# A change to a kernel

A Trainium2 kernel in raw Bass. Each change is traced through the code before it is run; then its result is given, and at the end why.

## The inputs

From the reference program:

~~~python
D_MODEL = 1024
BATCH = 1
SEQ = 2048
DEPTH = 1
CHUNK = 64
MIX_WIDTH = D_MODEL
ATTN_WIDTH = MIX_WIDTH // 2
SGU_WIDTH = MIX_WIDTH - ATTN_WIDTH
HEAD_DIM = 64
N_HEADS = ATTN_WIDTH // HEAD_DIM
KV_HEADS = 2
GQA_GROUP = N_HEADS // KV_HEADS
WINDOW = 128
WINDOW_CHUNKS = WINDOW // CHUNK
ROPE_THETA = 10000.0
SGU_BLOCK = 128
SGU_GROUPS = 4
SGU_GROUP_DIM = SGU_WIDTH // SGU_GROUPS
Q_DIM = N_HEADS * HEAD_DIM
KV_DIM = KV_HEADS * HEAD_DIM
IN_DIM = Q_DIM + 2 * KV_DIM + 2 * SGU_WIDTH
D_FF = int(math.ceil((8 * D_MODEL / 3) / 256) * 256)
NORM_EPS = 1e-6
NEG_INF = -1e30
kernel_name = "hymba_swa_sink_gmlp_sandwich_block"
_drawn_inputs = setup_inputs
def setup_inputs(seed: int = 0) -> dict:
    key = jax.random.key(seed)
    ks = jax.random.split(key, 18)
    f32 = jnp.float32
    def gain(k, n):
        return 1.0 + 0.05 * jax.random.normal(k, (DEPTH, n), f32)
    return {
        "x": jax.random.normal(ks[0], (BATCH, SEQ, D_MODEL), f32),
        "norm_mix_pre": gain(ks[1], D_MODEL),
        "norm_mix_post": gain(ks[2], D_MODEL),
        "w_in": jax.random.normal(ks[3], (DEPTH, D_MODEL, IN_DIM), f32) * D_MODEL ** -0.5,
        "attn_sinks": 0.5 * jax.random.normal(ks[4], (DEPTH, N_HEADS), f32),
        "sgu_ln_g": gain(ks[5], SGU_WIDTH),
        "sgu_ln_b": 0.02 * jax.random.normal(ks[6], (DEPTH, SGU_WIDTH), f32),
        "sgu_w": jax.random.normal(ks[7], (DEPTH, SGU_GROUPS, SGU_BLOCK, SGU_BLOCK), f32) * SGU_BLOCK ** -0.5,
        "sgu_b": 1.0 + 0.1 * jax.random.normal(ks[8], (DEPTH, SGU_GROUPS, SGU_BLOCK), f32),
        "norm_out_attn": gain(ks[9], ATTN_WIDTH),
        "norm_out_sgu": gain(ks[10], SGU_WIDTH),
        "w_out": jax.random.normal(ks[11], (DEPTH, MIX_WIDTH, D_MODEL), f32) * MIX_WIDTH ** -0.5,
        "norm_ffn_pre": gain(ks[12], D_MODEL),
        "norm_ffn_post": gain(ks[13], D_MODEL),
        "w_gate": jax.random.normal(ks[14], (DEPTH, D_MODEL, D_FF), f32) * D_MODEL ** -0.5,
        "w_up": jax.random.normal(ks[15], (DEPTH, D_MODEL, D_FF), f32) * D_MODEL ** -0.5,
        "w_down": jax.random.normal(ks[16], (DEPTH, D_FF, D_MODEL), f32) * D_FF ** -0.5,
    }
def setup_inputs(seed=0):
    import zlib
    import numpy as np
    out = dict(_drawn_inputs(seed))
    spreads = {}
    factors = {'attn_sinks': 8.0, 'sgu_ln_g': 3.015, 'sgu_ln_b': 7.019}
    for name, (base, spread) in spreads.items():
        noise = np.random.default_rng([zlib.crc32(name.encode()), seed]).standard_normal(out[name].shape)
        drawn = base * np.exp(spread * noise) if base else spread * noise
        out[name] = __import__('jax').numpy.asarray(drawn.astype(out[name].dtype))
    for name, factor in factors.items():
        out[name] = (out[name] * factor).astype(out[name].dtype)
    return out
~~~

## The kernel

This version passes the check below. Parts that the changes do not touch are left out, as marked.

~~~python
import numpy as np
import concourse.bass as bass
from concourse import mybir
F32 = mybir.dt.float32
F32R = mybir.dt.float32r
BF16 = mybir.dt.bfloat16
ALU = mybir.AluOpType
ACT = mybir.ActivationFunctionType
AX_X = mybir.AxisListType.X
P = 128
SEQ, D = 2048, 1024
KD = D // P
# ... lines 13 to 16 left out
SW = 512
# ... lines 18 to 29 left out
HK = KD // 2
# ... lines 31 to 40 left out
def build_kernel(nc, x, x_q, w_uv, w_qkv, w_out, w_gu, w_dn, gain_in, gain_out, post_mix, pre_ffn,
# ... lines 42 to 52 left out
    wu_raw = [at(f"wu_raw{i}", kb + 8, [HK, SW]) for i, kb in enumerate(w_at)]
# ... lines 54 to 152 left out
    T0 = nc.alloc_psum_tensor("T0", [P, 512], F32)
    T1 = nc.alloc_psum_tensor("T1", [P, 512], F32)
    S = nc.alloc_psum_tensor("S", [P, 2, 512], F32)
    ZA = nc.alloc_psum_tensor("ZA", [P, 2, 512], F32)
    ZB = nc.alloc_psum_tensor("ZB", [P, 2, 512], F32)
    T = [T0, T1]
    M = [ZA, ZB]
    GU = [[T0[:, :], T1[:, :], ZA[:, 0, :], ZA[:, 1, :]], [ZB[:, 0, :], ZB[:, 1, :], S[:, 0, :], S[:, 1, :]]]
    DN = [T0[:, :], T1[:, :]]
    BANK = (0, 1, 2, 3, 0, 1, 3)
    QB = [ZA[:, 0, 0:ZQ], ZA[:, 1, 0:ZQ], ZB[:, 0, 0:ZQ], ZB[:, 1, 0:ZQ]]
# ... lines 164 to 174 left out
    w_sum, w_hi_done, w_split = sem("w_sum"), sem("w_hi_done"), sem("w_split")
    hl_out, norm_step = sem("hl_out"), sem("norm_step")
    ssx_done, msx_ready, rstdx_ready = sem("ssx_done"), sem("msx_ready"), sem("rstdx_ready")
    in_done, in_copied, u2_first, u3_first = sem("in_done"), sem("in_copied"), sem("u2_first"), sem("u3_first")
    v12_first, v21_first, v22_first = sem("v12_first"), sem("v21_first"), sem("v22_first")
    gel_done = sem("gel_done")
    rstdv_ready, vn_ready, g_full = sem("rstdv_ready"), sem("vn_ready"), sem("g_full")
    sB_done, ssmix_done, msmix_ready, rsmix_ready = sem("sB_done"), sem("ssmix_done"), sem("msmix_ready"), sem("rsmix_ready")
    mix_done, mixB_out = sem("mix_done"), pair("mixB_out")
    hl_in = pair("hl_in")
    z11_done = sem("z11_done")
    rope_mul, rot_done, v_done, k_done = sem("rope_mul"), sem("rot_done"), sem("v_done"), sem("k_done")
    q_full, k_full, qT_done = sem("q_full"), sem("k_full"), sem("qT_done")
    s_full = sem("s_full")
    soft_step, exp_done = sem("soft_step"), sem("exp_done")
    pT_full, pTa_done, pTv_done = sem("pT_full"), sem("pTa_done"), sem("pTv_done")
    rden_done, pv_done = sem("rden_done"), sem("pv_done")
    aO_done = sem("aO_done")
    mixA_out = pair("mixA_out")
    wout_in = [sem(f"wout_in{c}") for c in range(KD)]
    wout_hi_done, wout_split = sem("wout_hi_done"), sem("wout_split")
    mix_in, xres_in, x1_out, h2_out = pair("mix_in"), pair("xres_in"), pair("x1_out"), sem("h2_out")
    mixT_full, mixT_hi_done, mixT_split, mm2_full = sem("mixT_full"), sem("mixT_hi_done"), sem("mixT_split"), sem("mm2_full")
    ssm_done, msm_ready, rstdm_ready = sem("ssm_done"), sem("msm_ready"), sem("rstdm_ready")
    y_done, x1_done, ssy_done, msy_ready = sem("y_done"), sem("x1_done"), sem("ssy_done"), sem("msy_ready")
    rstdy_ready, h2n_done, h2T_full = sem("rstdy_ready"), sem("h2n_done"), sem("h2T_full")
    quarter_done, sums_done = sem("quarter_done"), sem("sums_done")
    s_in = [sem(f"s_in{i}") for i in range(7)]
    s_hi_done, s_split = sem("s_hi_done"), sem("s_split")
    t_in = pair("t_in")
    tsum_done, t_hi_done, t_split = sem("tsum_done"), sem("t_hi_done"), sem("t_split")
    prod_done, pcopy_done = sem("prod_done"), sem("pcopy_done")
    u2_done, u3_done = sem("u2_done"), sem("u3_done")
    v22_done, v12_done, v21_done = sem("v22_done"), sem("v12_done"), sem("v21_done")
    th_done, sil_done, act_done, act_sums, act_out = sem("th_done"), sem("sil_done"), sem("act_done"), sem("act_sums"), sem("act_out")
    tb_in, tb_sub_in = [sem(f"tb_in{i}") for i in range(4)], pair("tb_sub_in")
    tb_sum, tb_hi_done, tb_split = sem("tb_sum"), sem("tb_hi_done"), sem("tb_split")
    sb_in = pair("sb_in")
    sb_hi_done, sb_split = sem("sb_hi_done"), sem("sb_split")
    dn_done, y_added = sem("dn_done"), sem("y_added")
    ssf_done, msf_ready, rstdf_ready = sem("ssf_done"), sem("msf_ready"), sem("rstdf_ready")
    ssl_done, tail_done = sem("ssl_done"), sem("tail_done")
    yf_done, out_done, x1r_in, out_stored = sem("yf_done"), sem("out_done"), pair("x1r_in"), sem("out_stored")
    def rows(t):
        return bass.ds(t * P, P)
    def flat(ap):
# ... lines 221 to 226 stand in the diff
        t = final_tile(f)
        e.wait_ge(x1r_in[f % 2], 16 * (f // 2 + 1))
        e.wait_ge(yf_done, f + 1)
        e.tensor_tensor(y[:, t, :], y[:, t, :], x1r[f % 2][:, :], ALU.add).then_inc(out_done, 1)
    def weight_group(g):
        return g if g < NG else 2 * NG - 1 - g
    def over_groups(e, body):
        for b in range(NB):
            body(b * NG, b, True, False)
            with e.Fori(1, NG - 1) as g:
                body(b * NG + g, b, False, False)
            body(b * NG + NG - 1, b, False, True)
    block = nc.Block()
    with block:
        @block.sync
        def _(e):
            e.dma_start(gq[:, :], gain_in).then_inc(gains_in, 16)
            def load_xq(j):
                if j >= 2:
                    e.wait_ge(in_done, 7 * (j - 1))
                if j >= 3:
                    e.wait_ge(hl_out, 64 * (j - 2))
                e.dma_start(lb_raw[j % 2][:, 0:4, :], x_q[NP - 1 - j, :, :, :]).then_inc(xq_in[j % 2], 16)
            def load_xs(j):
                for par in range(2):
                    if j:
                        e.wait_ge(ssx_done, 2 * j)
                    e.dma_start(xs[par][:, :], x[rows(2 * (NP - 1 - j) + par), :]).then_inc(xs_in[par], 16)
            def store_hl(j, c):
                first, end = ((1, 4), (4, 8))[c]
                e.wait_ge(lsplit, 3 * j + (1, 3)[c])
                e.dma_start(hl_d[NP - 1 - j, :, 0, first - 1:end - 1, :],
                            lb_hi[j % 2][:, first - 1:end - 1, :].bitcast(F32)).then_inc(hl_out, 16)
                e.dma_start(hl_d[NP - 1 - j, :, 1, first - 1:end - 1, :],
                            lb_lo[j % 2][:, first:end, :].bitcast(F32)).then_inc(hl_out, 16)
            def store_mixB(j):
                for i, par in enumerate((1, 0)):
                    e.wait_ge(mix_done, 2 * j + i + 1)
                    e.dma_start(mix_d[rows(2 * (NP - 1 - j) + par), AW:D], sB[par][:, :]).then_inc(mixB_out[par], 16)
            e.dma_start(lb_raw[0][:, 0:2, :], x_q[NP - 1, :, 0:2, :]).then_inc(xq_half, 16)
            e.dma_start(wu_b11[:, 0:2, :], w_uv[2, :, 0:2, :]).then_inc(w_in_loaded[B11], 16)
            e.dma_start(wu_b11[:, 2:4, :], w_uv[2, :, 2:4, :]).then_inc(b11_rest, 16)
            e.dma_start(lb_raw[0][:, 2:4, :], x_q[NP - 1, :, 2:4, :]).then_inc(xq_in[0], 16)
            e.dma_start(wu_b12[:, 0:2, :], w_uv[0, :, 0:2, :]).then_inc(w_in_loaded[B12], 16)
# ... lines 271 to 299 left out
            e.wait_ge(in_done, 7 * (NP - 2) + 4)
# ... lines 301 to 303 left out
            e.wait_ge(in_done, 7 * (NP - 2) + 5)
# ... lines 305 to 315 left out
            def load_mix(k):
                if k < 2:
                    e.wait_ge(in_done, 7 * (2 * NP - 1))
# ... lines 319 to 325 left out
            def load_wout(c):
                if c >= 5:
                    e.wait_ge(wout_split, c - 2)
                elif c in (1, 2):
                    e.wait_ge(wout_split, c)
                e.dma_start(wout_raw[c][:, :], w_out[chunk(c), :]).then_inc(wout_in[c], 16)
            e.wait_ge(w_sum, 4 + 3)
            e.dma_start(cs[:, :, :], rope).then_inc(cs_in, 16)
            e.wait_ge(w_sum, 4 + 4)
# ... lines 335 to 337 left out
            e.wait_ge(w_sum, 4 + 4)
# ... lines 339 to 341 left out
            for j in range(NP - 1):
                if j + 2 < NP - 1:
                    e.wait_ge(in_done, 7 * (NP + j + 1))
# ... lines 345 to 619 left out
        def _(e):
# ... lines 621 to 635 left out
            def left_hi(j, c):
# ... lines 637 to 642 left out
                if 2 <= j < NP:
                    e.wait_ge(in_done, 7 * (j - 1))
# ... lines 645 to 647 left out
            def wu_hi_part(slot, src, ks=slice(0, HK)):
                e.activation(wu_hi[slot][:, ks, :], src[:, ks, :], ACT.Copy).then_inc(w_hi_done, 1)
# ... lines 650 to 658 left out
            def uv_copy(j, c):
                e.wait_ge(in_done, 7 * j + c + 1)
                if j > 1:
                    e.wait_ge((u2_first, v22_first)[c], j - 1)
                if j == 1:
                    e.wait_ge(w_sum, 1)
                e.activation((bp1, bp5)[c][:, :], GU[j % 2][c], ACT.Copy).then_inc(in_copied, 1)
            def squares_B(j, par):
                e.wait_ge(sB_done, 2 * j + 2 - par)
                if j and par:
                    e.wait_ge(rsmix_ready, j)
                e.activation(squaresB[par][:, :], sB[par][:, :], ACT.Square, accum_out=ssB[:, par:par + 1]).then_inc(ssmix_done, 1)
            def mean_B(j):
                e.wait_ge(ssmix_done, 2 * j + 2)
                e.activation(msB[:, :], ssB[:, :], ACT.Copy, scale=1.0 / SW, bias=EPS).then_inc(msmix_ready, 1)
            def mix_B(j):
                e.wait_ge(rsmix_ready, j + 1)
                for par in (1, 0):
                    e.activation(sB[par][:, :], sB[par][:, :], ACT.Copy, scale=rsB[:, par:par + 1]).then_inc(mix_done, 1)
            def gelu_v(j, par):
                r = rstdx[:, 2 * (NP - 1 - j) + par:2 * (NP - 1 - j) + par + 1]
                dst = (bv12, bv22)[par]
                if par:
                    e.wait_ge(rstdx_ready, j + 1)
                if j:
                    e.wait_ge((v12_first, v22_first)[par], j)
                    e.activation(dst[:, :], dst[:, :], ACT.Gelu, scale=r).then_inc(gel_done, 1)
                else:
                    e.wait_ge(in_done, 4 + par)
                    e.wait_ge(w_split, 2)
                    e.wait_ge(w_sum, 4)
                    e.activation(dst[:, :], GU[0][1 + par], ACT.Gelu, scale=r).then_inc(gel_done, 1)
            def gelu_u(j, par):
                r = rstdx[:, 2 * (NP - 1 - j) + par:2 * (NP - 1 - j) + par + 1]
                if j == 0:
                    e.wait_ge(in_done, 6 + par)
                    src = GU[0][3 * par]
                elif par:
                    e.wait_ge(v21_first, j)
                    src = bv21[:, :]
                else:
                    e.wait_ge(in_done, 7 * j + 5)
                    src = GU[j % 2][0]
                if j:
                    e.wait_ge(sB_done, 2 * j)
                e.activation(gu[par][:, :], src, ACT.Gelu, scale=r).then_inc(gel_done, 1)
            def wq_hi_part(i):
                e.wait_ge(in_done, 7 * (NP - 1) + i + 1)
                t = UP_PRODUCTS[i][1]
                if t < R3:
                    src = wq_in[t]
                    e.wait_ge(w_in_loaded[t], 32 if t != B11 else 32)
                else:
# ... lines 712 to 717 stand in the diff
            wu_hi_part(0, wu_b11, slice(0, 2))
            e.wait_ge(b11_rest, 16)
            wu_hi_part(0, wu_b11, slice(2, 4))
            first_hi(1)
            e.wait_ge(w_in_loaded[B12], 16)
            e.activation(wu_hi[6][:, 0:2, :], wu_b12[:, 0:2, :], ACT.Copy).then_inc(b12_hi, 1)
            e.wait_ge(b12_rest, 16)
            wu_hi_part(6, wu_b12, slice(2, 4))
            e.wait_ge(w_in_loaded[B22], 16)
            wu_hi_part(5, wu_b22)
            e.wait_ge(w_in_loaded[B21], 16)
            wu_hi_part(4, wu_b21)
            scale_xq(1)
            e.wait_ge(w_sum, 1)
            wu_hi_part(1, wu_raw[1])
            left_hi(1, 0)
            e.wait_ge(w_sum, 2)
            wu_hi_part(2, wu_raw[2])
# ... lines 736 to 752 stand in the diff
            gelu_v(1, 1)
            stats_x(2)
            left_hi(2, 2)
# ... lines 756 to 776 stand in the diff
                    left_hi(j + 1, 0)
                    if j == 2:
                        stats_x(j + 1)
                else:
                    wq_hi_part(1)
                    wq_hi_part(2)
                if ahead:
                    left_hi(j + 1, 1)
                squares_B(j - 1, 1)
                gelu_v(j, 1)
                if not ahead:
                    wq_hi_part(3)
                gelu_u(j, 0)
                squares_B(j - 1, 0)
                mean_B(j - 1)
                if ahead:
                    left_hi(j + 1, 2)
                else:
                    wq_hi_part(4)
                mix_B(j - 1)
                gelu_v(j, 0)
                if not ahead:
                    wq_hi_part(5)
                gelu_u(j, 1)
            def qkv_copy(p, c):
                e.wait_ge(in_done, 7 * (NP + p) + c + 1)
                e.wait_ge((u2_first, v22_first)[c], NQ + p)
                e.activation((ap1, ap5)[c][:, :], QB[c], ACT.Copy).then_inc(in_copied, 1)
            def upper_left(p):
                e.wait_ge(in_done, 7 * (NP + p) + 5)
                if p:
                    e.wait_ge(rope_mul, 6 * p - 3)
                else:
                    e.wait_ge(sB_done, TILES)
                e.activation(z[0][:, 0:ZQ], QB[0], ACT.Copy).then_inc(z11_done, 1)
            def values(k):
                par = k % 2
                e.wait_ge(v22_first if par else v12_first, NQ + k // 2 + 1)
                if k == 0:
                    e.wait_ge(pool_consts, 6)
                if k >= 2:
                    e.wait_ge(pv_done, k - 1)
                r, v = rstdx[:, k:k + 1], z[par][:, AW + P:QKV]
                e.activation(vB[par][:, :], v, ACT.Copy, scale=r).then_inc(v_done, 1)
# ... lines 821 to 851 left out
            def wout_hi_part(c):
                if c >= 2:
                    e.wait_ge(in_done, 7 * (2 * NP - 1) + (1, 1, 2, 3, 3, 4)[c - 2])
# ... lines 855 to 857 left out
            def again_hi(c):
                if c == 0:
                    e.wait_ge(xq_scaled, NP)
                    e.wait_ge(in_done, 7 * (2 * NP - 2))
# ... lines 862 to 865 left out
            def mix_hi(k):
                if k < 2:
                    e.wait_ge(in_done, 7 * (2 * NP - 1))
# ... lines 869 to 896 left out
            mix_B(NP - 1)
# ... lines 898 to 983 left out
            def copy1(n, u):
# ... lines 985 to 987 left out
                e.activation(p1[:, :], GU[u][0], ACT.Copy).then_inc(pcopy_done, 1)
            def copy5(n, u):
# ... lines 990 to 992 left out
                e.activation(p5[:, :], GU[u][1], ACT.Copy).then_inc(pcopy_done, 1)
# ... lines 994 to 998 left out
            def group(g, b, first, last):
# ... lines 1000 to 1030 left out
                tanh(1, GU[0][0])
# ... lines 1032 to 1071 left out
            for it in range(7 * TILES // 2):
# ... lines 1073 to 1077 left out
                if m in (5, 6 if i else 7) and i < 6:
# ... lines 1079 to 1081 left out
                    elif i < 4:
# ... lines 1083 to 1097 left out
        def _(e):
# ... lines 1099 to 1104 left out
                                                 in1=lb_hi[0][:, quads, chunk(k)].bitcast(F32), op0=ALU.mult,
                                                 op1=ALU.subtract)
                ins.then_inc(lsplit, 2 - h)
            def left_sums(j):
                q = lb_raw[j % 2]
                e.wait_ge(xq_scaled, j)
                e.tensor_tensor(q[:, 4, :], q[:, 0, :], q[:, 3, :], ALU.add).then_inc(lsum_done, 1)
                e.wait_ge(lsum_done, 4 * j - 3)
                e.tensor_tensor(q[:, 5, :], q[:, 4, :], q[:, 1, :], ALU.subtract).then_inc(lsum_done, 1)
                e.tensor_tensor(q[:, 6, :], q[:, 1, :], q[:, 0, :], ALU.subtract).then_inc(lsum_done, 1)
                e.wait_ge(lsum_done, 4 * j - 2)
                e.tensor_tensor(q[:, 7, :], q[:, 2, :], q[:, 5, :], ALU.subtract).then_inc(lsum_done, 1)
            def left_lo(j, c):
                b = j % 2
                first, end = ((1, 4), (4, 6), (6, 8))[c]
                e.wait_ge(lsum_done, 4 * j)
                e.wait_ge(lhi_done, 3 * j + c + 1)
                e.tensor_tensor(lb_lo[b][:, first:end, :], lb_raw[b][:, first:end, :],
                                lb_hi[b][:, first - 1:end - 1, :].bitcast(F32), ALU.subtract).then_inc(lsplit, 1)
            def wu_lo_part(slot, src, done, ks=slice(0, HK)):
                e.wait_ge(w_hi_done, done)
                e.tensor_tensor(wu_lo[slot][:, ks, :], src[:, ks, :], wu_hi[slot][:, ks, :].bitcast(F32),
                                ALU.subtract).then_inc(w_split, 1)
            def wu_sum(i):
                if i == 1:
                    e.wait_ge(b11_rest, 16)
                    for ks in (slice(0, 2), slice(2, 4)):
                        e.wait_ge(w_in_loaded[B12] if ks.start == 0 else b12_rest, 16)
                        ins = e.tensor_tensor(wu_raw[1][:, ks, :], wu_b12[:, ks, :], wu_b11[:, ks, :], ALU.subtract)
                        if ks.start == 0:
                            wu_lo_part(5, wu_b22, 4)
                    ins.then_inc(w_sum, 1)
                if i == 2:
                    e.wait_ge(w_in_loaded[B22], 16)
                    e.wait_ge(w_sum, 1)
                    e.tensor_tensor(wu_raw[2][:, :, :], wu_b22[:, :, :], wu_raw[1][:, :, :],
                                    ALU.subtract).then_inc(w_sum, 1)
                if i == 3:
                    e.tensor_tensor(wu_raw[3][:, :, :], wu_b22[:, :, :], wu_b12[:, :, :], ALU.subtract).then_inc(w_sum, 1)
                if i == 6:
                    e.wait_ge(w_in_loaded[B21], 16)
                    e.wait_ge(w_sum, 2)
                    e.wait_ge(in_done, 3)
                    e.tensor_tensor(wu_raw[6][:, :, :], wu_b21[:, :, :], wu_raw[2][:, :, :],
# ... lines 1149 to 1155 stand in the diff
                    e.wait_ge(mixB_out[par], 16 * j)
                for g in range(SG):
                    ins = e.scalar_tensor_tensor(out=sB[par][:, chunk(g)], in0=bank[:, chunk(g)], scalar=sgub[:, g:g + 1],
                                                 in1=gu[par][:, chunk(g)], op0=ALU.add, op1=ALU.mult)
                ins.then_inc(sB_done, 1)
            def norm_stats(j, par):
                n = 2 * j + 1 - par
                src = (bv12, bv22)[par]
                e.wait_ge(gel_done, 4 * j + (3, 1)[par])
                e.bn_stats(st6[:, par, :], src[:, :]).then_inc(norm_step, 1)
                e.wait_ge(norm_step, 4 * n + 1)
                e.bn_aggr(mv[:, par, :], st6[:, par, :]).then_inc(norm_step, 1)
                e.wait_ge(norm_step, 4 * n + 2)
                e.tensor_scalar(varm[:, par:par + 1], mv[:, par, 1:2], EPS, None, ALU.add).then_inc(norm_step, 1)
                if n == 0:
                    e.wait_ge(consts, 16 * 6)
                e.scalar_tensor_tensor(out=tn[par][:, :], in0=src[:, :], scalar=mv[:, par, 0:1], in1=lng[:, :],
                                       op0=ALU.subtract, op1=ALU.mult).then_inc(norm_step, 1)
            def normed(j, par):
                n = 2 * j + 1 - par
                e.wait_ge(rstdv_ready, n + 1)
                e.wait_ge(norm_step, 4 * n + 4)
                if j:
                    e.wait_ge(g_full, n - 1)
                else:
                    e.wait_ge(w_sum, 4)
                e.scalar_tensor_tensor(out=vn[par][:, :], in0=tn[par][:, :], scalar=rstdv[:, par:par + 1], in1=lnb[:, :],
                                       op0=ALU.mult, op1=ALU.add).then_inc(vn_ready, 1)
            def uv_u2(j):
                e.wait_ge(in_done, 7 * j + 3)
                e.wait_ge(in_copied, 2 * j - 1)
                if j == 1:
                    e.wait_ge(w_sum, 1)
                e.tensor_tensor(bu2[:, :], GU[j % 2][2], bp1[:, :], ALU.add).then_inc(u2_first, 1)
            def uv_u3(j):
                e.wait_ge(in_done, 7 * j + (5 if j == 1 else 4))
                e.wait_ge(u2_first, j)
                if j > 1:
                    e.wait_ge(v22_first, j - 1)
                e.tensor_tensor(bu3[:, :], GU[j % 2][3], bu2[:, :], ALU.add).then_inc(u3_first, 1)
            def uv_corner(j):
                e.wait_ge(in_copied, 2 * j)
                e.wait_ge(u3_first, j)
                e.wait_ge(norm_step, 4 * (2 * j - 1))
                e.tensor_tensor(bv22[:, :], bu3[:, :], bp5[:, :], ALU.add).then_inc(v22_first, 1)
            def uv_upper(j):
                e.wait_ge(in_done, 7 * j + 6)
                e.wait_ge(norm_step, 8 * j)
                e.tensor_tensor(bv12[:, :], GU[j % 2][1], bu2[:, :], ALU.add).then_inc(v12_first, 1)
            def uv_lower(j):
                e.wait_ge(in_done, 7 * j + 7)
                e.wait_ge(gel_done, 4 * j)
                e.tensor_tensor(bv21[:, :], GU[j % 2][3], bu2[:, :], ALU.add).then_inc(v21_first, 1)
            def wq_sum(t):
                if t == R1:
                    e.wait_ge(in_done, 7 * (NP - 1))
                    e.wait_ge(w_in_loaded[B12], 32)
                    e.wait_ge(w_in_loaded[B11], 32)
                    e.tensor_tensor(wq_r1[:, :, :], wq_in[B12][:, :, :], wq_in[B11][:, :, :],
                                    ALU.subtract).then_inc(w_sum, 1)
                if t == R2:
                    e.wait_ge(w_in_loaded[B22], 32)
                    e.wait_ge(w_split, 9 + 1)
                    e.wait_ge(w_sum, 4 + 1)
                    e.tensor_tensor(wq_r2[:, :, :], wq_in[B22][:, :, :], wq_r1[:, :, :],
                                    ALU.subtract).then_inc(w_sum, 1)
                if t == R3:
                    e.wait_ge(in_done, 7 * (NP - 1) + 4)
                    e.tensor_tensor(wq_raw[3][:, :, :], wq_in[B22][:, :, :], wq_in[B12][:, :, :],
                                    ALU.subtract).then_inc(w_sum, 1)
                if t == R4:
                    e.wait_ge(in_done, 7 * NP)
                    e.wait_ge(w_in_loaded[B21], 32)
                    e.wait_ge(w_sum, 4 + 2)
                    e.tensor_tensor(wq_raw[6][:, :, :], wq_in[B21][:, :, :], wq_r2[:, :, :],
                                    ALU.subtract).then_inc(w_sum, 1)
            def wq_lo_part(i):
                t = UP_PRODUCTS[i][1]
                src = wq_in[t] if t < R3 else {R1: wq_r1, R2: wq_r2}[t] if t in (R1, R2) else wq_raw[i]
                e.wait_ge(w_hi_done, 9 + i + 1)
                e.tensor_tensor(wq_lo[i][:, :, :], src[:, :, :], wq_hi[i][:, :, :].bitcast(F32), ALU.subtract).then_inc(w_split, 1)
            e.wait_ge(gains_in, 16)
            first_lo(0)
            wu_lo_part(0, wu_b11, 1, slice(0, 2))
            wu_lo_part(0, wu_b11, 2, slice(2, 4))
            first_lo(1)
            e.wait_ge(b12_hi, 1)
            e.tensor_tensor(wu_lo[6][:, 0:2, :], wu_b12[:, 0:2, :], wu_hi[6][:, 0:2, :].bitcast(F32),
                            ALU.subtract).then_inc(b12_split, 1)
            wu_lo_part(6, wu_b12, 3, slice(2, 4))
            wu_sum(1)
            wu_lo_part(4, wu_b21, 5)
            wu_sum(2)
            left_sums(1)
# ... lines 1250 to 1270 stand in the diff
            gate(0, 1)
            gate(0, 0)
            uv_lower(1)
            left_lo(2, 2)
            normed(1, 1)
            norm_stats(1, 0)
            normed(1, 0)
            for j in range(2, NP):
                ahead = j + 1 < NP
                if not ahead:
                    wq_sum(R1)
                    wq_lo_part(0)
                    wq_sum(R2)
                uv_u2(j)
                if j > 2:
                    gate(j - 1, 1)
                uv_u3(j)
                uv_corner(j)
                if ahead:
                    left_sums(j + 1)
                    left_lo(j + 1, 0)
                if j == 2:
                    gate(j - 1, 1)
                if not ahead:
                    wq_lo_part(1)
                    wq_sum(R3)
                gate(j - 1, 0)
                if ahead:
                    left_lo(j + 1, 1)
                    norm_stats(j, 1)
                    uv_upper(j)
                    left_lo(j + 1, 2)
                    normed(j, 1)
                    norm_stats(j, 0)
                    uv_lower(j)
                    normed(j, 0)
                else:
                    uv_upper(j)
                    norm_stats(j, 1)
                    wq_lo_part(2)
                    normed(j, 1)
                    uv_lower(j)
                    wq_sum(R4)
                    wq_lo_part(3)
# ... lines 1315 to 1317 left out
            def qkv_u2(p):
                e.wait_ge(in_done, 7 * (NP + p) + 3)
                e.wait_ge(in_copied, 2 * (NQ + p) + 1)
                e.tensor_tensor(au2[:, :], QB[2], ap1[:, :], ALU.add).then_inc(u2_first, 1)
            def qkv_u3(p):
                e.wait_ge(in_done, 7 * (NP + p) + 4)
                e.wait_ge(u2_first, NQ + p + 1)
# ... lines 1325 to 1327 left out
            def qkv_upper(p):
                e.wait_ge(in_done, 7 * (NP + p) + 6)
# ... lines 1330 to 1334 left out
            def qkv_lower(p):
                e.wait_ge(in_done, 7 * (NP + p) + 7)
# ... lines 1337 to 1440 left out
            def again_sums():
                q = lb_raw[0]
                e.wait_ge(in_done, 7 * (2 * NP - 2))
# ... lines 1444 to 1452 left out
            def again_lo():
                e.wait_ge(lhi_done, 3 * NP + 1)
                e.wait_ge(in_done, 7 * (2 * NP - 2))
# ... lines 1456 to 1467 left out
            for j in range(NP):
# ... lines 1469 to 1477 left out
                if j == NP - 2:
                    left_lo(NP, 1)
# ... lines 1480 to 1493 left out
                if j == NP - 2:
                    left_lo(NP, 2)
# ... lines 1496 to 1583 left out
            def chain(n, u, g):
                e.wait_ge(prod_done, 7 * n + 3)
                e.wait_ge(pcopy_done, 2 * n + 1)
                e.tensor_tensor(u2[:, :], GU[u][2], p1[:, :], ALU.add).then_inc(u2_done, 1)
# ... lines 1588 to 1591 left out
                e.tensor_tensor(u3[:, :], GU[u][3], u2[:, :], ALU.add).then_inc(u3_done, 1)
# ... lines 1593 to 1596 left out
                elif not isinstance(g, int) or g:
                    e.wait_ge(act_done, 4 * g - 3)
                e.tensor_tensor(v22[:, :], u3[:, :], p5[:, :], ALU.add).then_inc(v22_done, 1)
            def upper(n, u):
                e.wait_ge(prod_done, 7 * n + 6)
                e.tensor_tensor(v12[:, :], GU[u][1], u2[:, :], ALU.add).then_inc(v12_done, 1)
            def lower(n, u):
                e.wait_ge(prod_done, 7 * n + 7)
                e.tensor_tensor(v21[:, :], GU[u][3], u2[:, :], ALU.add).then_inc(v21_done, 1)
# ... lines 1606 to 1612 left out
            def gated_start(g):
# ... lines 1614 to 1617 left out
                gated(1, GU[1][0])
# ... lines 1619 to 1632 left out
            def group(g, b, first, last):
# ... lines 1634 to 1639 left out
                elif first:
# ... lines 1641 to 1663 left out
                silu(4 * g + 2, 1, 1, GU[0][0])
# ... lines 1665 to 1802 left out
        def _(e):
# ... lines 1804 to 1810 left out
            def uv_first():
                c11, c12, c22, c21 = GU[0]
                first = ((1, c11), (0, c21))
                e.wait_ge(lhi_done, 2)
                for left, bank in first:
                    for k in range(HK):
                        if k % 2 == 0:
                            e.wait_ge(w_hi_done, k // 2 + 1)
                        e.matmul(bank, lb_hi[0][:, left, chunk(k)], wu_hi[0][:, k, :], start=k == 0,
                                 stop=False, skip_group_check=True)
                e.wait_ge(lsplit, 2)
                for left, bank in first:
                    for k in range(HK):
                        if k % 2 == 0:
                            e.wait_ge(w_split, k // 2 + 1)
                        e.matmul(bank, lb_lo[0][:, left, chunk(k)], wu_hi[0][:, k, :], start=False, stop=False,
                                 skip_group_check=True)
                        ins = e.matmul(bank, lb_hi[0][:, left, chunk(k)], wu_lo[0][:, k, :], start=False, stop=False,
                                       skip_group_check=True)
                ins.then_inc(in_done, 1)
                for slot, split, lefts, banks in ((6, 3, (1, 0), (c12, c22)), (5, 4, (2, 3), (c12, c22)),
                                                  (4, 5, (2, 3), (c11, c21))):
                    if slot == 5:
                        e.wait_ge(lsplit, 3)
                    for left, bank in zip(lefts, banks):
                        for k in range(HK):
                            if slot == 6 and k == 0:
                                e.wait_ge(b12_split, 1)
                            if k == (2 if slot == 6 else 0):
                                e.wait_ge(w_split, split)
                            hi, lo = lb_hi[0][:, left, chunk(k)], lb_lo[0][:, left, chunk(k)]
                            e.matmul(bank, hi, wu_hi[slot][:, k, :], start=slot == 6 and k == 0, stop=False, skip_group_check=True)
                            e.matmul(bank, hi, wu_lo[slot][:, k, :], start=False, stop=False, skip_group_check=True)
                            ins = e.matmul(bank, lo, wu_hi[slot][:, k, :], start=False, stop=slot < 6 and k == HK - 1,
                                           skip_group_check=True)
                        ins.then_inc(in_done, 1)
            def uv_product(j, i):
                b, (left, _) = j % 2, UP_PRODUCTS[i]
                if i < 2:
                    e.wait_ge(lsplit, 3 * j + i + 1)
                if i == 3:
                    e.wait_ge(lsplit, 3 * j + 3)
                if j == 1 and i in (1, 2, 3, 6):
                    e.wait_ge(w_split, {1: 6, 2: 7, 3: 8, 6: 9}[i])
                if j >= 2:
                    if i == 0:
                        e.wait_ge(gel_done, 4 * (j - 2) + 2)
                    if i == 1 and j == 2:
                        e.wait_ge(gel_done, 3)
                    if i == 1 and j > 2:
                        e.wait_ge(v12_first, j - 2)
                    if i in (2, 3):
                        e.wait_ge(sB_done, 2 * (j - 1))
                if i in (4, 5):
                    e.wait_ge(in_copied, 2 * (j - 1) + i - 3)
                if i == 6:
                    e.wait_ge(u3_first, j)
                bank = GU[b][BANK[i]]
                for k in range(HK):
                    w = slice(k * P, (k + 1) * P)
                    hi, lo = lb_hi[b][:, left, w], lb_lo[b][:, left + 1, w]
                    e.matmul(bank, hi, wu_hi[i][:, k, :], start=i < 4 and k == 0, stop=False, skip_group_check=True)
                    e.matmul(bank, hi, wu_lo[i][:, k, :], start=False, stop=False, skip_group_check=True)
                    ins = e.matmul(bank, lo, wu_hi[i][:, k, :], start=False, stop=k == HK - 1, skip_group_check=True)
                ins.then_inc(in_done, 1)
            def spatial(j, par):
                n = 2 * j + 1 - par
# ... lines 1878 to 1890 stand in the diff
            e.wait_ge(pool_consts, 3)
            filler(S[:, 0, chunk(0)], 38)
            uv_first()
# ... lines 1894 to 1903 stand in the diff
                b, (left, _) = (p + 1) % 2, UP_PRODUCTS[i]
                if ks[0] == 0:
                    if p == 0:
                        e.wait_ge(w_split, 9 + i + 1)
                        if i in (0, 1):
                            e.wait_ge(sB_done, 2 * (NP - 1))
                        if i == 2:
                            e.wait_ge(gel_done, 4 * (NP - 1) + 2)
                        if i == 3:
                            e.wait_ge(v12_first, NQ)
                    else:
                        if i == 0 and p < NP - 1:
                            e.wait_ge(hl_in[b], 32 * ((p + 1) // 2))
                        if p == NP - 1 and i in (0, 1, 3):
                            e.wait_ge(lsplit, 3 * NP + (1, 2, 0, 3)[i])
                        if i < 4:
                            e.wait_ge((z11_done, v12_first, u2_first, v21_first)[i], (0, NQ, NQ, NQ)[i] + p)
                    if i in (4, 5):
                        e.wait_ge(in_copied, 2 * (NQ + p) + i - 3)
                    if i == 6:
                        e.wait_ge(u3_first, NQ + p + 1)
                bank = QB[BANK[i]]
                for k in ks:
                    w = slice(k * P, (k + 1) * P)
                    hi, lo = lb_hi[b][:, left, w], lb_lo[b][:, left + 1, w]
                    e.matmul(bank, hi, wq_hi[i][:, k, :], start=i < 4 and k == 0, stop=False, skip_group_check=True)
                    e.matmul(bank, hi, wq_lo[i][:, k, :], start=False, stop=False, skip_group_check=True)
                    ins = e.matmul(bank, lo, wq_hi[i][:, k, :], start=False, stop=k == HK - 1, skip_group_check=True)
                if ks[-1] == HK - 1:
                    ins.then_inc(in_done, 1)
            def turn_qk(k):
                e.wait_ge(rot_done, 2 * k + 2)
                if k:
                    e.wait_ge(aO_done, k - 1)
                    e.wait_ge(k_done, 3 * k)
                if k == TILES - 2:
                    e.wait_ge(mixT_split, 2)
                for i in range(PAIRS):
                    ins = e.transpose(T0[:, chunk(i)], qrot[:, chunk(i)], ident[:, :])
                ins.then_inc(q_full, 1)
                e.transpose(T1[:, 0:P], krot[:, :], ident[:, :]).then_inc(k_full, 1)
            def scores(k):
                if k == 0:
                    e.wait_ge(pool_consts, 6)
# ... lines 1948 to 1996 left out
            def out_units(k, first, end):
                par = k % 2
                if first == 0:
# ... lines 2000 to 2003 left out
                    if k == 1:
                        e.wait_ge(u2_first, NQ + NP)
# ... lines 2006 to 2019 left out
            for i in range(7):
                qkv_product(0, i)
                if i in (2, 4):
                    spatial(NP - 1, 1 - i // 4)
# ... lines 2024 to 2082 left out
            def up_half(n, g, u, b, first, begin):
                for i, (s, t) in enumerate(UP_PRODUCTS):
# ... lines 2085 to 2103 left out
                    bank = GU[u][i if i < 4 else (0, 1, 3)[i - 4]]
                    for k in range(HK):
                        w = slice(k * P, (k + 1) * P)
                        hi, lo = t_hi[u][:, t - 1, w], t_lo[u][:, t, w]
                        e.matmul(bank, hi, s_hi[i][:, :, w], start=i < 4 and k == 0, stop=False, skip_group_check=True)
                        e.matmul(bank, hi, s_lo[i][:, :, w], start=False, stop=False, skip_group_check=True)
                        ins = e.matmul(bank, lo, s_hi[i][:, :, w], start=False, stop=k == HK - 1, skip_group_check=True)
# ... lines 2111 to 2180 left out
~~~

## The check

Each version is built for the chip and then run in the instruction-level simulator with its race detector on. The run must end, and the outputs must be finite and agree with the reference within bounds. A version can fail by a data race, a semaphore race, a deadlock, NaN or inf, wrong values, a read of memory that it has not written, or a refusal by the build. The simulator fills memory that was never written with NaN and refuses most reads of bytes that still belong to an earlier tile.

## Change 1, to the kernel above

~~~diff
--- before.py
+++ after.py
@@ -221,6 +221,8 @@
         return ap.rearrange("p a n -> p (a n)")
     def chunk(c):
         return slice(c * P, (c + 1) * P)
+    def spatial_bank(j, par):
+        return GU[1][2] if (j, par) == (0, 0) else GU[j % 2][2 + par]
     def final_tile(f):
         return 2 * f + 1 if f < TILES // 2 else 2 * f - TILES
     def add_x1(e, f):
@@ -712,6 +714,7 @@
                     src = {R1: wq_r1, R2: wq_r2}[t] if t in (R1, R2) else wq_raw[i]
                     e.wait_ge(w_sum, 4 + {R1: 1, R2: 2, R3: 3, R4: 4}[t])
                 e.activation(wq_hi[i][:, :, :], src[:, :, :], ACT.Copy).then_inc(w_hi_done, 1)
+            e.preload_act_table(ACT.Gelu)
             e.wait_ge(gains_in, 16)
             first_hi(0)
             e.wait_ge(w_in_loaded[B11], 16)
@@ -736,17 +739,17 @@
             left_hi(1, 1)
             left_hi(1, 2)
             stats_x(0)
+            uv_copy(1, 0)
             e.wait_ge(w_sum, 3)
+            wu_hi_part(3, wu_raw[3])
+            uv_copy(1, 1)
+            e.wait_ge(w_sum, 4)
             wu_hi_part(6, wu_raw[6])
-            uv_copy(1, 0)
-            e.wait_ge(w_sum, 4)
-            wu_hi_part(3, wu_raw[3])
+            gelu_v(0, 1)
             stats_x(1)
-            gelu_v(0, 1)
             gelu_u(0, 0)
             gelu_v(0, 0)
             gelu_u(0, 1)
-            uv_copy(1, 1)
             scale_xq(2)
             left_hi(2, 0)
             left_hi(2, 1)
@@ -756,21 +759,24 @@
             gelu_u(1, 0)
             gelu_v(1, 0)
             gelu_u(1, 1)
+            uv_copy(2, 0)
+            uv_copy(2, 1)
             squares_B(0, 1)
             squares_B(0, 0)
             mean_B(0)
             for j in range(2, NP):
                 ahead = j + 1 < NP
-                if j == 2:
-                    mix_B(0)
-                uv_copy(j, 0)
+                if j > 2:
+                    uv_copy(j, 0)
                 if j == 2:
                     scale_xq(j + 1)
+                    mix_B(0)
                 elif ahead:
                     stats_x(j + 1)
                 else:
                     wq_hi_part(0)
-                uv_copy(j, 1)
+                if j > 2:
+                    uv_copy(j, 1)
                 if ahead:
                     if j > 2:
                         scale_xq(j + 1)
@@ -1149,7 +1155,7 @@
                                     ALU.subtract).then_inc(w_sum, 1)
             def gate(j, par):
                 n = 2 * j + 1 - par
-                bank = GU[j % 2][2 + par]
+                bank = spatial_bank(j, par)
                 e.wait_ge(g_full, n + 1)
                 e.wait_ge(gel_done, 4 * j + (2, 4)[par])
                 if j:
@@ -1250,21 +1256,21 @@
             left_lo(1, 0)
             wu_lo_part(1, wu_raw[1], 6)
             left_lo(1, 1)
-            wu_sum(6)
             wu_lo_part(2, wu_raw[2], 7)
             wu_sum(3)
             left_lo(1, 2)
-            wu_lo_part(3, wu_raw[3], 9)
-            wu_lo_part(6, wu_raw[6], 8)
+            wu_lo_part(3, wu_raw[3], 8)
+            wu_sum(6)
             uv_u2(1)
             norm_stats(0, 1)
+            wu_lo_part(6, wu_raw[6], 9)
             uv_u3(1)
             normed(0, 1)
             uv_corner(1)
+            left_sums(2)
+            left_lo(2, 0)
             norm_stats(0, 0)
-            left_sums(2)
             normed(0, 0)
-            left_lo(2, 0)
             left_lo(2, 1)
             norm_stats(1, 1)
             uv_upper(1)
@@ -1878,13 +1884,15 @@
                 if n == 0:
                     e.wait_ge(pool_consts, 4)
                 e.wait_ge(vn_ready, n + 1)
-                if j == 0:
+                if j == 0 and par == 0:
+                    e.wait_ge(u2_first, 1)
+                elif j == 0:
                     e.wait_ge(gel_done, 4)
                 elif par:
                     e.wait_ge(v21_first, j)
                 else:
                     e.wait_ge(u2_first, j)
-                bank = GU[j % 2][2 + par]
+                bank = spatial_bank(j, par)
                 for g in range(SG):
                     ins = e.matmul(bank[:, chunk(g)], sgu_w[:, g, :], vn[par][:, chunk(g)], start=True, stop=True)
                 ins.then_inc(g_full, 1)
@@ -1894,10 +1902,11 @@
             for i in (0, 1, 2, 4, 3, 5, 6):
                 uv_product(1, i)
             spatial(0, 1)
-            spatial(0, 0)
             for j in range(2, NP):
                 for i in range(7):
                     uv_product(j, i)
+                    if j == 2 and i == 0:
+                        spatial(0, 0)
                     if i in (2, 4):
                         spatial(j - 1, 1 - i // 4)
             def qkv_product(p, i, ks=range(HK)):
~~~

### Trace

1. The hunks, in order.
- `spatial_bank`: (0,0) moves from `GU[0][2]` = `ZA[:,0]` to `GU[1][2]` = `S[:,0]`.
- Scalar start: adds `e.preload_act_table(ACT.Gelu)`.
- Scalar middle: swaps the high parts of slots 3 and 6 and moves `uv_copy(1,0)`, `uv_copy(1,1)` and `gelu_v(0,1)`; touches `w_hi_done`, `in_copied`, `gel_done`.
- Scalar loop: `uv_copy(2,*)` goes ahead of `squares_B(0,*)`; `mix_B(0)` goes after `scale_xq(3)`.
- `gate`: the bank comes from `spatial_bank`.
- Vector: `wu_sum(6)` moves behind `wu_lo_part(2)`, `wu_sum(3)` and `wu_lo_part(3)`; `left_sums(2)` and `left_lo(2,0)` move up.
- Tensor: `spatial(0,0)` waits on `u2_first` and is issued after `uv_product(2,0)`.

2. Bank S0. Can `spatial(0,0)` overwrite product (1,2)? That product is the only product of trip 1 with `BANK` index 2. `uv_u2(1)` reads it and increments `u2_first` to 1, and `spatial(0,0)` waits for `u2_first` 1. The next writer of S0 is `spatial(1,0)`, issued after product (2,4). Product (2,2), earlier on the same queue, carries `e.wait_ge(sB_done, 2 * (j - 1))` = 2, so `gate(0,0)` has read S0 by then. The filler on S0 runs before `uv_first`. The bank move holds. `spatial(0,1)` stays on ZA1 with `gel_done` 4, after `gelu_u(0,1)` has read it.

3. Does putting `spatial(0,0)` after product (2,0) make a cycle? Product (2,0) needs `lsplit` 7 from `left_lo(2,0)`. That stands on Vector before `norm_stats(0,0)`, and `gate(0,0)` comes much later. It also needs `gel_done` 2, meaning `gelu_u(0,0)` has read T0: the order is still `gelu_v(0,1)`, `gelu_u(0,0)`, `gelu_v(0,0)`, `gelu_u(0,1)`. `left_sums(2)` needs `scale_xq(2)`, which follows gelus that need only `in_done` up to 7, `w_split` 2 and `w_sum` 4. No cycle.

4. Counts of `w_hi_done`: slot 0 in two parts gives 1 and 2, slot 6 (B12) 3, slot 5 4, slot 4 5, slot 1 6, slot 2 7, then slot 3 8 and slot 6 9. `wu_lo_part(3, wu_raw[3], 8)` and `wu_lo_part(6, wu_raw[6], 9)` agree. `w_split`: slot 1 6, slot 2 7, slot 3 8, slot 6 9, matching `{1: 6, 2: 7, 3: 8, 6: 9}`. `w_sum` 3 now means the slot 3 sum and 4 the slot 6 sum; Scalar waits 3 before slot 3 and 4 before slot 6.

5. Progress in that stretch. `uv_copy(1,0)` needs `in_done` 8, so product (1,0), which needs `lsplit` 4, given earlier by `left_lo(1,0)`. `uv_copy(1,1)` needs `in_done` 9: `w_split` 6 and `lsplit` 5 are also earlier. `wu_lo_part(3)` waits for `w_hi_done` 8, behind `uv_copy(1,0)` and `w_sum` 3, and `wu_sum(3)` precedes it. `wu_sum(6)` then gives `w_sum` 4. `uv_u2(1)` needs `in_done` 10 and `in_copied` 1; `uv_u3(1)` needs 12, which includes products 4 and 3. All are reachable.

6. The copies' new places. `uv_copy(1,c)` writes `bp1` and `bp5` behind `w_sum` 1, but no longer behind every weight sum. The addresses of `bp1` and `bp5` are left out; the explicit wait on `w_sum` 1 suggests that the bytes last belong to a block read by `wu_sum(1)`. Not settled further.

7. Moved read: `wu_sum(6)` computes `wu_b21 - wu_raw[2]`. Who writes those bytes before the read? `wu_sum(2)` writes `wu_raw[2]`. Before the change Vector read it in `wu_sum(6)`, then ran `wu_lo_part(2, wu_raw[2], 7)`, which writes `wu_lo[2]`. Now that write comes first. Does `wu_lo[2]` share bytes with `wu_raw[2]`?

8. The declaration of `wu_lo` is left out, but the printed lines narrow it. `wu_raw` is placed at `kb + 8` for every slot in `w_at` by one formula, and one `[HK, SW]` block is 4·512·4 = 8 KiB, so it lies 8 KiB past the slot's base. `wu_sum(6)` has `e.wait_ge(in_done, 3)` before writing `wu_raw[6]`. Values 2 and 3 are the two slot 6 products, which read `wu_hi[6]` and `wu_lo[6]`; that wait fits `wu_raw[6]` lying on one of them. It cannot lie on `wu_hi[6]`: the low part subtracts the high part from the raw after the high part is written, and would give zero. So `wu_raw[6]` is likely `wu_lo[6]`, split in place, and the same formula then makes `wu_raw[2]` `wu_lo[2]`.

9. Cross-checks. The old order read each raw sum before its low part: `wu_sum(2)` reads `wu_raw[1]` before `wu_lo_part(1)`, and `wu_sum(6)` read `wu_raw[2]` before `wu_lo_part(2)`. The QKV weights, whose `wq_sum(R4)` reads its R2 sum late, keep R1 and R2 in separate `wq_r1` and `wq_r2`, and use `wq_raw` only for the sums 3 and 6 that nothing sums again. This fits in-place splitting.

10. Consequence. At the new `wu_sum(6)`, `wu_raw[2]` holds the rounding remainder of the sum, near zero. Slot 6 becomes about `B21` where it should be `B21 - B22 + B12 - B11`. Product 6 of every trip from j = 1 uses it in `GU[j % 2][3]`, and `uv_lower` adds that to `bu2` to form `bv21`. That feeds `gelu_u(j,1)` and so the SGU half of 7 of the 8 row pairs. The error is of the size of the values and stays finite.

11. Would the race detector stop it earlier? The late read follows the low-part write on the same engine, and the Trainium skill's VectorE page says the drain does not make a same-engine read-after-write safe. There is a chain, though: `wu_lo_part(2)` precedes `wu_sum(3)` on the FIFO queue, `w_sum` 3 lets Scalar run `wu_hi_part(3)`, and `w_hi_done` 8 is awaited in `wu_lo_part(3)`, ahead of `wu_sum(6)`. The write is ordered before the read, so no race is reported there.

12. The rest. `uv_copy(2,0)` and `uv_copy(2,1)` need `in_done` 15 and 16 and `u2_first`, `v22_first` 1; product (2,1) follows `spatial(0,0)`, whose `vn_ready` 2 does not depend on those copies. `mix_B(0)` after `scale_xq(3)` keeps its `rsmix_ready` wait. Whether the builder has `preload_act_table` cannot be seen; the Trainium skill does describe table loads as instructions of that engine.

13. Weighing. The bank move, counts and progress hold. The moved `wu_sum(6)` should read overwritten bytes on every schedule, in order and finite. Wrong values are expected first; the remaining doubt is the unseen placement of `wu_lo` and of the copies' buffers.

Verdict before the run: it gives wrong values (chance of passing: 9 in 100).

### Result

The version read memory that it had not written, or went out of bounds.

~~~text
RuntimeError: Attempt to read data for sbuf tensor wu_raw2_51 (id: 8) accessed memory that's potentially conflicting with
  - wu_lo2_58 (line 51, 
~~~

## Trying a fix

Steps 7 to 10 found it: the message, cut after line 51, names `wu_raw2_51` and `wu_lo2_58` as conflicting. The repair puts `wu_sum(6)` back before `wu_lo_part(2, wu_raw[2], 7)`; as slot 3 becomes `w_sum` 4, `wu_hi_part(3)` must wait for 4.

~~~diff
--- before.py
+++ after.py
@@ -741,5 +741,5 @@
             stats_x(0)
             uv_copy(1, 0)
-            e.wait_ge(w_sum, 3)
+            e.wait_ge(w_sum, 4)
             wu_hi_part(3, wu_raw[3])
             uv_copy(1, 1)
@@ -1257,9 +1257,9 @@
             wu_lo_part(1, wu_raw[1], 6)
             left_lo(1, 1)
+            wu_sum(6)
             wu_lo_part(2, wu_raw[2], 7)
             wu_sum(3)
             left_lo(1, 2)
             wu_lo_part(3, wu_raw[3], 8)
-            wu_sum(6)
             uv_u2(1)
             norm_stats(0, 1)
~~~

`wu_sum(6)` reads the whole sum again, and the sums regain the meaning of counts 3 and 4 of the passing kernel. The high parts keep counts 8 and 9. `wu_sum(3)` needs only `w_hi_done` 7 ahead of it, which Scalar gives before the new wait, so no cycle arises. The remaining risk is a hidden fault in the moved copies or in the bank move, whose buffers are partly unseen. Chance of passing: 82 in 100.

The patched version passed the check.

The run confirms the restored read order and the new count together; no run tested either hunk alone, and the patched version was not run on a chip. The patch cures the fault but gives up the late `wu_sum(6)` and slot 3's high part ahead of that sum. The forecast's "needs only `w_hi_done` 7" is false: `wu_sum(6)`, now ahead of `wu_sum(3)`, also waits for `in_done` 3, which `uv_first` gives.

## Why change 1 failed

The rule comes from the check: most reads of a tensor are refused while its bytes were last written under another name, even by an ordered write. Before the change `wu_sum(6)` stood ahead of `wu_lo_part(2, ...)`, and that order protected its read of `wu_raw[2]`.

A chip would be harmed too, by the code: the low part's write is ordered before the moved read, so `wu_raw[6]` would be formed from overwritten bytes. The resulting error was not run.

The trace in hindsight. Steps 7 and 8 reached the pair and the overlap; the step that misjudged the outcome is 13. Step 11 asked only "Would the race detector stop it earlier?" and step 13 concluded "in order and finite. Wrong values are expected first", assuming that an ordered read would be allowed to finish. The check refuses this read by which tensor the bytes belong to, whatever the order, so the run stops before any output can be compared.

Step 10 also overstates the spread: `bv21` feeds `gelu_u(j,1)`, hence `gu[1]` and `sB[1]` only, so one row tile of each affected pair would be wrong, not the whole pair. Step 8's "`wu_raw[2]` `wu_lo[2]`" claims identity; the message shows only overlap. Step 3's "need only" leaves out `rstdx_ready` 1, which `gelu_v(0,1)` also awaits. Step 6's "no longer behind every weight sum" fits `uv_copy(1,1)` alone: before the change `uv_copy(1,0)` stood behind `w_sum` 3 but ahead of the wait for 4.

The open point of step 6 hid no second fault for `uv_copy(1,0)`: the patched version keeps it ahead of the wait on the later sums and passes. It puts `uv_copy(1,1)` behind `w_sum` 4 again, so its run does not test that copy's place in the change.

To carry over. When a reordering moves a read of a buffer behind a write to another tensor, such as the low part of its own split, check whether that tensor shares its bytes; if so, this simulator refuses most such reads, even where the write and read are properly ordered, before wrong values can appear.
